# Trunk layers: SwiGLU block, attention and HGRN mixing, second SwiGLU block

A Trainium2 kernel in Tile, and a series of changes to it. Each change is traced through the code, then its result is given.

For each layer, trunk_step runs a SwiGLU block, mixing, the w_out projection and a second SwiGLU block, with the 576 columns held as two halves of 288. run_phase walks a list of weight items: w_dma loads a raw tile, w_split writes its whi/wlo pair, product multiplies it with the xh/xl operands (hh/hl for the down projection) into PSUM, and evac drains the result. While the pool resid is open, the pairs rotate over wp (WBUF slots) and st["xw"] (XBUF slots); mixing closes resid after item 7 and opens the pools hgrn, samp and prom instead. In mixing, side and rest pull the generators sample, prompt, hgrn and anorm step by step, so their instructions are interleaved with the projections. Tile derives waits from the accesses, from the slots of each tag and from memory that one pool takes over from a closed one.

## The inputs

The reference program's inputs, by name, type and shape:

~~~text
x_prompt: float32 [1, 512, 1024]
x_sample: float32 [8, 8, 1024]
cache_attn_k: float32 [2, 8, 2048, 8, 64]
cache_attn_v: float32 [2, 8, 2048, 8, 64]
state_hgrn: float32 [2, 8, 4, 128, 128]
ff1_pre_g: float32 [2, 1024]
ff1_w_gate: float32 [2, 1024, 2816]
ff1_w_up: float32 [2, 1024, 2816]
ff1_w_down: float32 [2, 2816, 1024]
ff1_post_g: float32 [2, 1024]
mix_pre_g: float32 [2, 1024]
w_in: float32 [2, 1024, 3584]
attn_norm_g: float32 [2, 512]
hgrn_lb_logits: float32 [2, 512]
hgrn_norm_g: float32 [2, 128]
w_out: float32 [2, 1024, 1024]
mix_post_g: float32 [2, 1024]
ff2_pre_g: float32 [2, 1024]
ff2_w_gate: float32 [2, 1024, 2816]
ff2_w_up: float32 [2, 1024, 2816]
ff2_w_down: float32 [2, 2816, 1024]
ff2_post_g: float32 [2, 1024]
~~~

## The kernel

This version passes the check below. Parts that the changes do not touch are left out, as marked.

~~~python
import math
from contextlib import ExitStack
import numpy as np
import concourse.bass as bass
import concourse.tile as tile
from concourse import mybir
from concourse._compat import with_exitstack
F32 = mybir.dt.float32
F32R = mybir.dt.float32r
U8 = mybir.dt.uint8
AF = mybir.ActivationFunctionType
ALU = mybir.AluOpType
AX = mybir.AxisListType
PSUM = bass.MemoryType.PSUM
DRAM = bass.MemoryType.DRAM
P = 128
D = 1024
NJ = 8
NF = 22
CHUNKS = ((0, 8), (8, 15), (15, 22))
H = 288
HP = 256
NB = 8
EPS = 1e-6
LAG = 3
GRP = 4
WBUF = 4
XBUF = 4
ZBUF = 2
ABUF = 2
KVB = 5
G_OFF = {}
_o = 0
for _n, _w in (("ff1_pre_g", 8), ("ff1_post_g", 8), ("mix_pre_g", 8), ("attn_norm_g", 4), ("hgrn_norm_g", 1),
               ("mix_post_g", 8), ("ff2_pre_g", 8), ("ff2_post_g", 8)):
    G_OFF[_n] = (_o, _w)
    _o += _w
G_W = _o
LEVELS = (1, 2, 4, 8, 16, 32, 64)
NLM = 5
@with_exitstack
def trunk_step(ctx: ExitStack, tc: tile.TileContext, a, L):
    nc = tc.nc
    pe, act, dve, pool, sp = nc.tensor, nc.scalar, nc.vector, nc.gpsimd, nc.sync
    def f(ap):
        return ap.bitcast(F32)
    cp = ctx.enter_context(tc.tile_pool(name="consts", bufs=1))
    wp = ctx.enter_context(tc.tile_pool(name="weights", bufs=1))
    xnp = ctx.enter_context(tc.tile_pool(name="normed", bufs=1))
    yp = ctx.enter_context(tc.tile_pool(name="ybuf", bufs=1))
    tp = ctx.enter_context(tc.tile_pool(name="temps", bufs=1))
    dp = ctx.enter_context(tc.tile_pool(name="spill", bufs=1, space=DRAM))
    ps_mm = ctx.enter_context(tc.tile_pool(name="ps_mm", bufs=2, space=PSUM))
    ps_hg = ctx.enter_context(tc.tile_pool(name="ps_hg", bufs=2, space=PSUM))
    items = []
    for l in range(L):
        ff = {}
        for w in (0, 1):
            ff[w] = []
            for k0, k1 in CHUNKS:
                for ft in range(k0, k1):
                    for gu in (0, 1):
                        ff[w].append((a["wgu"][l, w, ft, gu], NJ))
                for m in range(NJ):
                    ff[w].append((a["wd"][l, w, m, :, k0 * P:k1 * P], k1 - k0))
        items += ff[0]
        for m in range(28):
            items.append((a["w_in"][l, m], NJ))
# ... lines 69 to 73 left out
    def w_dma():
        i = st["dma"]
        if i >= len(items):
            return
        st["dma"] += 1
        src, k = items[i]
        raw[i] = wp.tile([P, NJ * P], F32, name="wraw", tag="wraw", bufs=2)
        if i == 0:
            return
        sp.dma_start(raw[i][:, :k * P], src)
    def w_split():
        i = st["split"]
        if i >= len(items):
            return
        while st["dma"] <= i:
            w_dma()
        st["split"] += 1
        n = items[i][1] * P
        pool_, nb = wp, WBUF
        if st["xw"] is not None:
            st["rot"] = (st["rot"] + 1) % (WBUF + XBUF)
            if st["rot"] >= WBUF:
                pool_, nb = st["xw"], XBUF
        whi[i] = pool_.tile([P, NJ * P], F32R, name="whi", tag="whi", bufs=nb)
        wlo[i] = pool_.tile([P, NJ * P], F32R, name="wlo", tag="wlo", bufs=nb)
# ... lines 99 to 103 left out
    def w_get(i):
        while st["split"] <= i:
            w_split()
    def w_ahead(i):
        while st["split"] <= min(i + 1, len(items) - 1):
            w_split()
        while st["dma"] < min(st["split"] + 2, len(items)):
            w_dma()
    def const(name, shape):
        return cp.tile(shape, F32, name=name)
# ... lines 114 to 119 left out
    lmask = cp.tile([P, NLM, 32], U8, name="lmask")
# ... lines 121 to 123 left out
    ones = cp.tile([P, 1], F32, name="ones")
    dve.memset(ones[:], 1.0)
    warm = cp.tile([P, 1], F32, name="warm")
# ... lines 127 to 129 left out
    nhalf = cp.tile([P, 4], F32, name="nhalf")
    dve.memset(nhalf[:], -0.5)
    def g_of(l, name):
        o, w = G_OFF[name]
        return gain[:, l, o:o + w]
# ... lines 135 to 137 left out
    lbm = cp.tile([P, 4], F32, name="lbm")
    lbe = cp.tile([P, L, 4], F32, name="lbe")
    lbs = cp.tile([P, 4], F32, name="lbs")
    fsc = cp.tile([P, L, 4], F32, name="fsc")
    fof = cp.tile([P, L, 4], F32, name="fof")
    nfs = cp.tile([P, L, 4], F32, name="nfs")
# ... lines 144 to 169 left out
    def tmp(name="tmp"):
        return tp.tile([P, H], F32, name=name, tag="tmp", bufs=6)
    def stats(acc, inv, out_psum=False, tag="rb"):
        s = ps_hg.tile([P, 512], F32, name="stat", tag="hg")
        for c in range(3):
            pe.matmul(s[:96, c:c + 1], acc[:, 96 * c:96 * c + 96], ones[:, 0:1], start=True, stop=True)
        sm = tp.tile([96, 4], F32, name="sm", tag="sm", bufs=2)
# ... lines 177 to 179 left out
        b = ps_hg.tile([P, 512], F32, name="bc", tag="hg")
# ... lines 181 to 184 left out
        rb = tp.tile([P, H], F32, name="rb", tag=tag, bufs=1)
        act.activation(rb[:], b[:, :H], AF.Copy)
        return rb[:]
    class Chain:
        def __init__(self, hf, gen):
            self.hf, self.jn, self.r, self.done = hf, 0, None, False
            self.gen = gen(self)
        def step(self):
            if not self.done:
                try:
                    next(self.gen)
                except StopIteration:
                    self.done = True
        def until(self, jn):
            while self.jn < jn and not self.done:
                self.step()
        def until_r(self):
            while self.r is None and not self.done:
                self.step()
    active = []
    def hook():
        for c in active[:]:
            c.step()
            if c.done:
                active.remove(c)
    xt, xh, xl, rn = [None, None], [None, None], [None, None], [None, None]
    def new_xn(hf):
        xh[hf] = xnp.tile([P, NJ, H], F32R, name=f"xh{hf}")
        xl[hf] = xnp.tile([P, NJ, H], F32R, name=f"xl{hf}")
    def square_acc(acc, v, j, eng):
        if j == 0:
            act.activation(acc[:], v, AF.Square)
        else:
            sq = tmp("sq")
            act.activation(sq[:], v, AF.Square)
            eng.tensor_tensor(acc[:], acc[:], sq[:], op=ALU.add)
    def new_acc(hf):
        return tp.tile([P, H], F32, name="acc", tag=f"acc{hf}", bufs=1)
    def split_pair(hf, gn, jp, x, gains=True):
        js = slice(2 * jp, 2 * jp + 2)
        if gains:
            for j in (2 * jp, 2 * jp + 1):
                act.activation(xh[hf][:, j, :], x[:, j, :], AF.Copy, scale=gn[:, j:j + 1])
                dve.scalar_tensor_tensor(xl[hf][:, j, :], x[:, j, :], gn[:, j:j + 1], f(xh[hf][:, j, :]),
                                         op0=ALU.mult, op1=ALU.subtract)
        else:
            act.activation(xh[hf][:, js, :], x[:, js, :], AF.Copy)
            dve.tensor_tensor(xl[hf][:, js, :], x[:, js, :], f(xh[hf][:, js, :]), op=ALU.subtract)
    def pair_stats(hf, x, sq, self):
        for jp in range(NJ // 2):
            js = slice(2 * jp, 2 * jp + 2)
            act.activation(sq[:, js, :], x[:, js, :], AF.Square)
            if jp:
                dve.tensor_tensor(sq[:, 0:2, :], sq[:, 0:2, :], sq[:, js, :], op=ALU.add)
        dve.tensor_tensor(sq[:, 0, :], sq[:, 0, :], sq[:, 1, :], op=ALU.add)
        self.r = rn[hf] = yield from stats(sq[:, 0, :], 1.0 / D, tag=f"rn{hf}")
    def start_chain(hf, gn):
        def gen(self):
            x = xt[hf]
            new_xn(hf)
            for jp in range(NJ // 2):
                split_pair(hf, gn, jp, x)
                self.jn += 2
                yield
            sq = yp.tile([P, NJ, H], F32, name=f"y{hf}")
            yield from pair_stats(hf, x, sq, self)
        return Chain(hf, gen)
    def block_chain(hf, y, yacc, gn, spill=None, out=None):
        def gen(self):
            x = xt[hf]
            yield
            rb = yield from stats(yacc, 1.0 / D)
            if gn is not None:
                new_xn(hf)
            last = gn is None and hf == 1
            for jp in (3, 0, 1, 2) if last else range(NJ // 2):
                js = slice(2 * jp, 2 * jp + 2)
                if last and jp == 3:
                    for j in (6, 7):
                        pool.tensor_tensor(y[:, j, :], y[:, j, :], rb, op=ALU.mult)
                        pool.tensor_tensor(x[:, j, :], x[:, j, :], y[:, j, :], op=ALU.add)
                    act.dma_start(out[:, js, :], x[:, js, :])
                    continue
                ins = dve.tensor_tensor(y[:, js, :], y[:, js, :], rb[:, None, :].to_broadcast([P, 2, H]), op=ALU.mult)
                if last:
                    tc.keep_in_program_order(ins)
                dve.tensor_tensor(x[:, js, :], x[:, js, :], y[:, js, :], op=ALU.add)
                if gn is not None:
                    yield
                    split_pair(hf, gn, jp, x)
                    self.jn += 2
                    yield
                else:
                    sp.dma_start(out[:, js, :], x[:, js, :])
                    yield
            if gn is None:
                return
            yield from pair_stats(hf, x, y, self)
            if spill is not None:
                yield
                sp.dma_start(spill, x[:])
        return Chain(hf, gen)
    late = []
    def flush_late():
        q = late[:]
        del late[:]
        for c in q:
            c()
    def product(group, order=None, chain=None):
# ... lines 294 to 297 left out
        for n, j in enumerate(order):
# ... lines 299 to 301 left out
            for ps, i, xhi, xlo in group:
# ... lines 303 to 305 left out
                pe.matmul(ps, wl[:, s], xhi[:, j, :], start=False, stop=(n == k - 1))
            if len(group) > 1 or n == k // 2 - 1:
                hook()
    def run_phase(n, operand, evac, chains, order=None, lag=LAG, side=None, on_done=None):
        i0 = st["next"]
        st["next"] += n
        def issue(idx, hf):
            group, tiles = [], []
            if idx[0] == 0:
                chains[hf].until(1)
            for i in idx:
                pst, xhi, xlo = operand(i, hf)
                group.append((pst[:, :H], i0 + i, xhi, xlo))
                tiles.append(pst)
            first = idx[0] == 0
            product(group, order if first else None, chains[hf] if first else None)
            flush_late()
            if hf == 0:
                w_ahead(i0 + idx[-1])
            else:
                w_ahead(i0 + idx[0])
            hook()
            if first:
                chains[hf].until_r()
            for i, pst in zip(idx, tiles):
                evac(i, hf, pst)
                if i == n - 1 and on_done is not None:
                    active.append(on_done(hf))
                if side is not None:
                    side(i, hf)
        g = list(range(GRP))
        issue(g, 0)
        issue(g, 1)
        for i in range(GRP, n):
            issue([i], 0)
            if i - lag >= GRP:
                issue([i - lag], 1)
        for i in range(max(GRP, n - lag), n):
            issue([i], 1)
        flush_late()
    def swiglu(l, w, chains, gp, mk_chain, side=None):
        with ExitStack() as es:
            hpool = es.enter_context(tc.tile_pool(name="hid", bufs=1))
            ps_gu = es.enter_context(tc.tile_pool(name="ps_gu", bufs=4, space=PSUM))
            sched = []
            for c, (k0, k1) in enumerate(CHUNKS):
                for ft in range(k0, k1):
                    sched += [("g", c, ft - k0), ("u", c, ft - k0)]
                for m in range(NJ):
                    sched.append(("d", c, m))
            n = len(sched)
            hh, hl, y, yacc, gate = {}, {}, {}, {}, {}
            for hf in (0, 1):
                yacc[hf] = None
            def operand(i, hf):
                kind, c, m = sched[i]
                if kind == "d":
                    return ps_mm.tile([P, 512], F32, name="mm", tag="mm"), hh[c, hf], hl[c, hf]
                if (c, hf) not in hh:
                    hh[c, hf] = hpool.tile([P, NJ, H], F32R, name=f"hh{hf}")
                    hl[c, hf] = hpool.tile([P, NJ, H], F32R, name=f"hl{hf}")
                if hf and i < 2:
                    return ps_mm.tile([P, 512], F32, name="mm", tag="mm"), xh[hf], xl[hf]
                return ps_gu.tile([P, 512], F32, name="gu", tag="gu"), xh[hf], xl[hf]
            def evac(i, hf, pst):
                kind, c, m = sched[i]
                ps = pst[:, :H]
                if kind == "g":
                    g = tmp("gate")
                    dve.tensor_tensor(g[:], ps, rn[hf], op=ALU.mult)
                    act.activation(g[:], g[:], AF.Silu)
                    pool.tensor_tensor(g[:], g[:], rn[hf], op=ALU.mult)
                    gate[hf] = g
                elif kind == "u":
                    h = tmp("hid")
                    dve.tensor_tensor(h[:], ps, gate[hf][:], op=ALU.mult)
                    act.activation(hh[c, hf][:, m, :], h[:], AF.Copy)
                    late.append(lambda: dve.tensor_tensor(hl[c, hf][:, m, :], h[:], f(hh[c, hf][:, m, :]),
                                                          op=ALU.subtract))
                else:
                    if hf not in y:
                        y[hf] = yp.tile([P, NJ, H], F32, name=f"y{hf}")
                    ym = y[hf][:, m, :]
                    if c == 0:
                        act.activation(ym, ps, AF.Copy)
                    else:
                        dve.tensor_tensor(ym, ps, ym, op=ALU.add)
                    if c == len(CHUNKS) - 1:
                        if m == 0:
                            yacc[hf] = new_acc(hf)
                            act.activation(yacc[hf][:], ym, AF.Square)
                        else:
                            square_acc(yacc[hf], ym, m, dve if m == NJ - 1 else pool)
                        act.activation(ym, ym, AF.Copy, scale=gp[:, m:m + 1])
            nxt = [None, None]
            def on_done(hf):
                nxt[hf] = mk_chain(hf, y[hf], yacc[hf])
                return nxt[hf]
            run_phase(n, operand, evac, chains, side=side, on_done=on_done)
        return nxt
    def mixing(l, chains, xpool_close, x_spill):
        o = [None, None]
        with ExitStack() as es:
            qp = es.enter_context(tc.tile_pool(name="qkv", bufs=1))
            aq = qp.tile([P, 4, 2, H], F32, name="aq")
            ak = qp.tile([P, 4, 2, H], F32, name="ak")
            vt = qp.tile([P, 4, 512], F32, name="vt")
            vts = qp.tile([64, 512], F32, name="vts")
            ps_sa = es.enter_context(tc.tile_pool(name="ps_sa", bufs=2, space=PSUM))
            ps_pr = es.enter_context(tc.tile_pool(name="ps_pr", bufs=2, space=PSUM))
            z = {}
            pools = {}
            flags = {"av": False}
            def o_tile(hf):
                if o[hf] is None:
                    o[hf] = yp.tile([P, NJ, H], F32, name=f"y{hf}")
                return o[hf]
            def operand(i, hf):
                if i < GRP:
                    pl, tg = ((ps_mm, "mm"), (ps_mm, "mm"), (ps_sa, "sa"), (ps_sa, "sa"))[i]
                    if hf and i >= 2:
                        pl, tg = ps_pr, "pr"
                else:
                    pl, tg = ps_mm, "mm"
                return pl.tile([P, 512], F32, name="mm", tag=tg), xh[hf], xl[hf]
            def zt(name, h):
                if (name, h) not in z:
                    z[name, h] = pools["hp"].tile([P, 2, H], F32, name=name, bufs=ZBUF)
                return z[name, h]
            def tok_major(src, hf, dst, dst_s, cols):
                ps = ps_pr.tile([P, 512], F32, name="tr", tag="pr")
                for q in range(2):
                    pe.transpose(ps[:, q * P:(q + 1) * P], src[:, q * P:(q + 1) * P], ident[:])
                pe.matmul(ps[32 * hf:32 * hf + 32, 2 * P:3 * P], src[:, HP:H], ident[:], start=True, stop=True,
                          tile_position=(0, 32 * hf))
                act.activation(dst[:, 2 * hf:2 * hf + 2, cols], ps[:, :HP].rearrange("p (a b) -> p a b", a=2), AF.Copy)
                act.activation(dst_s[32 * hf:32 * hf + 32, cols], ps[32 * hf:32 * hf + 32, 2 * P:3 * P], AF.Copy)
            def evac(i, hf, pst):
                ps = pst[:, :H]
                r = rn[hf]
                if i < 8:
                    dst = (aq if i < 4 else ak)[:, i % 4, hf, :]
                    dve.tensor_tensor(dst, ps, r, op=ALU.mult)
                    if i == 7 and hf == 1:
                        late.append(lambda: sp.dma_start(a["o_k"][l], ak[:]))
                    return
                t = tmp("z")
                if i < 12 or (i < 24 and i % 3 == 2):
                    dve.tensor_tensor(t[:], ps, r, op=ALU.mult)
                else:
                    dve.scalar_tensor_tensor(t[:], ps, 0.5, r, op0=ALU.mult, op1=ALU.mult)
                    th = tmp("th")
                    act.activation(th[:], t[:], AF.Tanh)
                if i < 12:
                    m = i - 8
                    sp.dma_start(a["o_v"][l, :, m, hf, :], t[:])
                    late.append(lambda: tok_major(t, hf, vt, vts, slice(m * P, (m + 1) * P)))
                    return
                h, kind = divmod(i - 12, 3) if i < 24 else (i - 24, 3)
                if hf == 0 and kind < 3 and h >= 2:
                    while stage[h - 2] < kind + 1:
                        drain()
                if kind == 0:
                    dve.tensor_scalar(zt("zf", h)[:, hf, :], th[:], fsc[:, l, h:h + 1], fof[:, l, h:h + 1],
                                      op0=ALU.mult, op1=ALU.add)
                    pool.tensor_scalar(zt("zk", h)[:, hf, :], th[:], nfs[:, l, h:h + 1], fsc[:, l, h:h + 1],
                                       op0=ALU.mult, op1=ALU.add)
                elif kind == 1:
                    dve.scalar_tensor_tensor(zt("zq", h)[:, hf, :], th[:], 1.0, t[:], op0=ALU.add, op1=ALU.mult)
                elif kind == 2:
                    if ("vh", h) not in z:
                        z["vh", h] = pools["hp"].tile([P, 4, P], F32, name="vh", bufs=ZBUF)
                        z["vhs", h] = pools["hp"].tile([64, P], F32, name="vhs", bufs=ZBUF)
                    late.append(lambda: tok_major(t, hf, z["vh", h], z["vhs", h], slice(0, P)))
                else:
                    dve.scalar_tensor_tensor(t[:], th[:], 1.0, t[:], op0=ALU.add, op1=ALU.mult)
                    gates.append((h, hf, t))
            gates = []
            left = [12, 12]
            gated = [0, 0]
            normed = [False, False]
            def gate_outputs():
                for h, hf, t in gates[:]:
                    if h in hg_done:
                        oh = o[hf][:, 4 + h, :]
                        dve.scalar_tensor_tensor(oh, t[:], g_of(l, "hgrn_norm_g"), oh, op0=ALU.mult, op1=ALU.mult)
                        gates.remove((h, hf, t))
                        gated[hf] += 1
            hg_done = set()
            stage = [0] * 4
            def pcol(t, c):
                return t[:, c // 2, (c % 2) * P:(c % 2) * P + P]
            def hgrn(h):
                hp = pools["hp"]
                zf, zk, zq = z["zf", h], z["zk", h], z["zq", h]
                vh, vhs = z["vh", h], z["vhs", h]
                while h and stage[h - 1] < 0.5:
                    yield
                A = hp.tile([P, 4, P], F32, name="A", bufs=ABUF)
                As = hp.tile([64, 64], F32, name="As", bufs=ABUF)
                pool.memset(A[:], 0.0)
                pool.memset(As[:], 0.0)
                A32 = hp.tile([P, 5, 32], F32, name="A32", bufs=ABUF)
                def blk(t, c, b, n):
                    return t[:, c // 2, (c % 2) * P + b * n:(c % 2) * P + b * n + n]
                def level_mm(samp):
                    ps = ps_hg.tile([P, 512], F32, name="lev", tag="hg")
                    for c in range(4):
                        for b in range(4):
                            pe.matmul(ps[32 * b:32 * b + 32, 32 * c:32 * c + 32], blk(zk, c, b, 32), blk(zq, c, b, 32),
                                      start=True, stop=True, tile_position=(0, 32 * b))
                    if samp:
                        for hf in (0, 1):
                            pe.matmul(ps[32 * hf:32 * hf + 32, P:P + 32], zk[:, hf, HP:H], zq[:, hf, HP:H],
                                      start=True, stop=True, tile_position=(0, 32 * hf))
                    return ps, ps[:, :P].rearrange("p (a b) -> p a b", b=32), ps[:64, P:P + 32]
# ... lines 522 to 527 left out
                for li, m in enumerate(LEVELS):
# ... lines 529 to 542 left out
                    elif m == 32:
                        ps = ps_hg.tile([P, 512], F32, name="lev", tag="hg")
# ... lines 545 to 551 left out
                    else:
                        ps = ps_hg.tile([P, 512], F32, name="lev", tag="hg")
# ... lines 554 to 557 left out
                    if samp:
# ... lines 559 to 568 left out
                        else:
                            d2 = hp.tile([P, nb], F32, name=f"d{2 * m}", bufs=2 if m == 4 else 1)
# ... lines 571 to 575 left out
                    else:
                        nb = HP // (2 * m)
                        d2 = hp.tile([P, 2, nb], F32, name=f"d{2 * m}", bufs=2 if m == 64 else 1)
# ... lines 579 to 590 left out
                stage[h] = 0.5
                while h and stage[h - 1] < 4:
                    yield
                s0 = hp.tile([P, NB, P], F32, name="s0")
                sp.dma_start(s0[:], a["s0"][l, h])
                kt = hp.tile([P, 4, P], F32, name="kt", tag="kt", bufs=1)
                kts = hp.tile([64, P], F32, name="kts")
                ps = ps_hg.tile([P, 512], F32, name="ktp", tag="hg")
# ... lines 599 to 601 left out
                ps = ps_hg.tile([P, 512], F32, name="ktps", tag="hg")
# ... lines 603 to 608 left out
                ps = ps_hg.tile([P, 512], F32, name="kv", tag="hg")
                for c in range(4):
                    pe.matmul(ps[:, c * P:(c + 1) * P], kt[:, c, :], vh[:, c, :], start=True, stop=True)
                S = hp.tile([P, 4, P], F32, name="S")
# ... lines 613 to 617 left out
                pos = ps_hg.tile([P, 512], F32, name="pos", tag="hg")
# ... lines 619 to 627 left out
                po = ps_hg.tile([P, 512], F32, name="po", tag="hg")
# ... lines 629 to 640 left out
                vm = hp.tile([64, 4, P], F32, name="vm", tag="kt", bufs=1)
                dve.tensor_tensor(vm[:], vhs[:, None, :].to_broadcast([64, 4, P]),
                                  bmask[:, :, None].to_broadcast([64, 4, P]), op=ALU.mult)
                for g in range(2):
                    ps = ps_hg.tile([P, 512], F32, name="snew", tag="hg")
# ... lines 646 to 659 left out
            def prompt_unit(p, i, alt):
                n = (i + 1) * P
                if alt == 1:
                    pl, tg = ps_sa, "sa"
                    S = pools["sp"].tile([P, 1344], F32, name="ss")
                    pt = pools["sp"].tile([P, 11, P], F32, name="pts")[:].rearrange("p a b -> p (a b)")
                elif alt == 2:
                    pl, tg = ps_mm, "mm"
                    S = pools["hp"].tile([P, NB, P], F32, name="s0")[:].rearrange("p a b -> p (a b)")
                    pt = [pools["hp"].tile([P, 4, P], F32, name="A", bufs=ABUF)[:].rearrange("p a b -> p (a b)") for _ in (0, 1)]
                else:
                    pl, tg = ps_pr, "pr"
                    S = pools["pp"].tile([P, 1024], F32, name="S")
                    pt = pools["pp"].tile([P, 1024], F32, name="pt")[:]
                S = {s: S[:, s * 512:s * 512 + n] for s in (0, 1)}
                pt = {s: pt[s][:, :n] if alt == 2 else pt[:, s * 512:s * 512 + n] for s in (0, 1)}
                mx = tp.tile([P, 4], F32, name="mx", tag="mx", bufs=4)
                pss = [pl.tile([P, 512], F32, name="psc", tag=tg) for _ in (0, 1)]
# ... lines 678 to 698 left out
                for s in (0, 1):
                    ps = pl.tile([P, 512], F32, name="ptp", tag=tg)
# ... lines 701 to 707 left out
                po = pl.tile([P, 512], F32, name="ppv", tag=tg)
# ... lines 709 to 715 left out
            def prompt(alt):
                while units:
                    p, i = units.pop(0)
                    yield from prompt_unit(p, i, alt)
                    left[i // 2] -= 1
            kvq = []
            kvs = {"n": 0}
            def kv_load():
# ... lines 724 to 728 left out
                t = pools["sp"].tile([P, 512], F32, name="kv", tag="kv", bufs=KVB)
# ... lines 730 to 736 left out
            def sample():
                spl = pools["sp"]
                qbd = spl.tile([P, NB, 4, 32], F32, name="qbd")
                pool.memset(qbd[:], 0.0)
                for s in (0, 1):
                    for hf in (0, 1):
                        for bb in (0, 1):
                            src = aq[64 * s:64 * s + 64, :, hf, HP:H].rearrange("q p (b t) -> q b p t", t=8)
                            c0 = 16 * bb + 8 * s
                            dve.tensor_copy(qbd[64 * s:64 * s + 64, 4 * hf + bb:4 * hf + 4:2, :, c0:c0 + 8],
                                            src[:, bb::2])
                for _ in range(KVB - 1):
                    kv_load()
                yield
                for bp in range(NB // 2):
                    S = spl.tile([P, 1344], F32, name="ss")
                    mx = tp.tile([P, 8], F32, name="smx", tag="smx", bufs=2)
                    def masked(ps, c0, n, bias, g, view=None):
                        out, src = S[:, c0:c0 + n], ps[:, :n]
                        if view:
                            out = out.rearrange("p (a b) -> p a b", b=view)
                            src = src.rearrange("p (a b) -> p a b", b=view)
                        dve.tensor_tensor_reduce(out=out, in0=src, in1=bias, scale=0.125, scalar=-3e38,
                                                 op0=ALU.add, op1=ALU.max, accum_out=mx[:, g:g + 1])
                    def scores(ps, c, bb, rhs):
                        for p in range(4):
                            pe.matmul(ps[32 * p:32 * p + 32, c], qbd[:, 2 * bp + bb, p, :], rhs(p),
                                      start=(bb == 0), stop=(bb == 1), tile_position=(0, 32 * p))
                    for g, (c0, c1) in enumerate(((0, 2), (2, 3), (3, 5))):
                        ps = ps_sa.tile([P, 512], F32, name="sc", tag="sa")
# ... lines 767 to 782 left out
                    ps = ps_sa.tile([P, 512], F32, name="scn", tag="sa")
# ... lines 784 to 790 left out
                    pt = spl.tile([P, 11, P], F32, name="pts")
                    for g in range(3):
                        ps = ps_sa.tile([P, 512], F32, name="ptps", tag="sa")
# ... lines 794 to 806 left out
                    for bb in (0, 1):
                        po = ps_sa.tile([P, 512], F32, name="pov", tag="sa")
                        for kt in range(11):
                            while kt == 10 and not flags["av"]:
                                yield
                            if kt < 10:
# ... lines 813 to 823 left out
                        yield
                        ps = ps_sa.tile([P, 512], F32, name="otr", tag="sa")
                        pe.transpose(ps[:, :P], ob, ident[:])
                        b = 2 * bp + bb
                        for s in (0, 1):
                            c0 = 16 * bb + 8 * s
                            src = ps[64 * s:64 * s + 64, :P].rearrange("q (p t) -> q p t", p=4)[:, :, c0:c0 + 8]
                            dst = o_tile(b // 4)[64 * s:64 * s + 64, 0:4, HP + 8 * (b % 4):HP + 8 * (b % 4) + 8]
                            act.activation(dst, src, AF.Copy)
                        left[b // 4] -= 1
                        yield
            def pull(g):
                try:
                    next(g)
                    return True
                except StopIteration:
                    return False
            hg = []
            smp, prm = [], []
            def pull_all(lst, k):
                for _ in range(k):
                    while lst and not pull(lst[0]):
                        lst.pop(0)
            def side(i, hf):
                if i == 7 and hf == 1:
                    for c in chains:
                        while not c.done:
                            c.step()
                    st["xw"] = None
                    xpool_close()
                    pools["hp"] = es.enter_context(tc.tile_pool(name="hgrn", bufs=1, side="right"))
                    pools["sp"] = es.enter_context(tc.tile_pool(name="samp", bufs=1))
                    pools["pp"] = es.enter_context(tc.tile_pool(name="prom", bufs=1))
                    smp.append(sample())
                if i < 8:
                    return
                if i == 11 and hf == 1:
                    flush_late()
                    flags["av"] = True
                    prm.append(prompt(0))
                pull_all(smp, 4)
                pull_hg(2)
                pull_all(prm, 2)
                pull_all(an, 1)
                gate_outputs()
                if 12 <= i < 24 and hf == 1 and i % 3 == 2:
                    flush_late()
                    hg.append(hgrn((i - 12) // 3))
            def drain():
                pull_hg(1)
                pull_all(smp, 2)
                pull_all(prm, 1)
            def pull_hg(k):
                for _ in range(k):
                    for g in hg[:2]:
                        if not pull(g):
                            hg.remove(g)
            oa_g = g_of(l, "attn_norm_g")
            def anorm(hf):
                while left[hf]:
                    yield
                acc = new_acc(hf)
                for j in range(4):
                    square_acc(acc, o[hf][:, j, :], j, pool)
                yield
                rb = yield from stats(acc, 1.0 / 512)
                yield
                for j in range(4):
                    dve.scalar_tensor_tensor(o[hf][:, j, :], o[hf][:, j, :], oa_g[:, j:j + 1], rb,
                                             op0=ALU.mult, op1=ALU.mult)
                normed[hf] = True
            an = [anorm(0), anorm(1)]
            def rest():
                if not smp and prm and not alt:
                    alt.append(prompt(1))
                if not hg and prm and not alt2 and tail["on"]:
                    alt2.append(prompt(2))
                pull_all(smp, 2)
                pull_all(prm, 1)
                pull_all(alt, 1)
                pull_all(alt2, 1)
                pull_hg(1)
                pull_all(an, 1)
                gate_outputs()
                flush_late()
            alt, alt2, tail = [], [], {"on": False}
            def o_chain(hf):
                def gen(self):
                    while not normed[hf] or gated[hf] < 4:
                        rest()
                    new_xn(hf)
                    for jp in range(4):
                        split_pair(hf, None, jp, o[hf], gains=False)
                        self.jn += 2
                        yield
                    self.r = True
                return Chain(hf, gen)
            oc = [o_chain(0), o_chain(1)]
            run_phase(28, operand, evac, chains, lag=0, side=side, on_done=lambda hf: oc[hf])
            tail["on"] = True
            while hg or prm or smp or alt or alt2 or an or gates:
                rest()
        return oc
    def w_out(l, chains, gp, mk_chain):
        y, yacc = {}, {}
        with tc.tile_pool(name="ps_wo", bufs=4, space=PSUM) as ps_wo:
            def operand(i, hf):
                if i < GRP:
                    return ps_wo.tile([P, 512], F32, name="wo", tag="wo"), xh[hf], xl[hf]
                return ps_mm.tile([P, 512], F32, name="mm", tag="mm"), xh[hf], xl[hf]
            def evac(i, hf, pst):
                ps = pst[:, :H]
                if i == 0:
                    y[hf] = yp.tile([P, NJ, H], F32, name=f"y{hf}")
                    yacc[hf] = new_acc(hf)
                square_acc(yacc[hf], ps, i, dve if i == NJ - 1 else pool)
                act.activation(y[hf][:, i, :], ps, AF.Copy, scale=gp[:, i:i + 1])
                if i == 3 and hf == 0:
                    act.activation(warm[:], y[hf][:, i, 0:1], AF.Silu)
            nxt = [None, None]
            def on_done(hf):
                nxt[hf] = mk_chain(hf, y[hf], yacc[hf])
                return nxt[hf]
            run_phase(NJ, operand, evac, chains, on_done=on_done)
        return nxt
    xs = ExitStack()
    def x_tiles():
        st["xw"] = xs.enter_context(tc.tile_pool(name="resid", bufs=1, side="right"))
        for hf in (0, 1):
            xt[hf] = st["xw"].tile([P, NJ, H], F32, name=f"x{hf}")
    def x_load(src, hf, q):
        sp.dma_start(xt[hf][:, 2 * q:2 * q + 2, :], src[:, 2 * q:2 * q + 2, :])
    x_tiles()
    w_dma()
    for q in (0, 1):
        c = slice(q * 4 * P, (q + 1) * 4 * P)
        sp.dma_start(raw[0][:, c], items[0][0][:, c])
        x_load(a["x"][0], 0, q)
    w_split()
    x_load(a["x"][0], 0, 2)
    x_load(a["x"][0], 0, 3)
    w_dma()
    x_load(a["x"][1], 1, 0)
    w_dma()
    for q in (1, 2, 3):
        x_load(a["x"][1], 1, q)
    chains = [start_chain(hf, g_of(0, "ff1_pre_g")) for hf in (0, 1)]
    active += chains
    def first(i, hf):
        if i == 8 and hf == 0:
            late_consts()
    for l in range(L):
        spill = [dp.tile([P, NJ, H], F32, name=f"xs{l}_{hf}") for hf in (0, 1)]
        chains = swiglu(l, 0, chains, g_of(l, "ff1_post_g"), lambda hf, y, acc: block_chain(
            hf, y, acc, g_of(l, "mix_pre_g"), spill=spill[hf][:]), side=first if l == 0 else None)
        oc = mixing(l, chains, xs.close, spill)
        x_tiles()
        for hf in (0, 1):
            for q in range(4):
                x_load(spill[hf], hf, q)
        chains = w_out(l, oc, g_of(l, "mix_post_g"), lambda hf, y, acc: block_chain(
            hf, y, acc, g_of(l, "ff2_pre_g")))
        chains = swiglu(l, 1, chains, g_of(l, "ff2_post_g"), lambda hf, y, acc: block_chain(
            hf, y, acc, g_of(l + 1, "ff1_pre_g") if l + 1 < L else None, out=a["o_y"][hf]))
    for c in chains:
        while not c.done:
            c.step()
    xs.close()
def _tiles(w):
    *b, K, M = w.shape
    n = len(b)
    t = w.reshape(*b, K // P, P, M // P, P)
    t = np.transpose(t, (*range(n), n + 2, n + 1, n, n + 3))
    return np.ascontiguousarray(t).reshape(*b, M // P, P, K)
def _cols(v):
    L = v.shape[0]
    return np.transpose(v.reshape(L, -1, P), (2, 0, 1))
def _cnt(dist):
    c = np.zeros(dist.shape, np.float64)
    for w, d in ((128, 1), (512, 4), (2048, 16)):
        c += (dist >= 0) & (dist <= w) & (dist % d == 0)
    with np.errstate(divide="ignore"):
        return np.where(c > 0, 8.0 * np.log(np.maximum(c, 1)), -1e30).astype(np.float32)
def _masks():
    c = {}
    c["ident"] = np.eye(P, dtype=np.float32)
    t, x = np.arange(P)[:, None], np.arange(512)[None, :]
    c["pbias"] = _cnt(t + 384 - x)
    row = np.arange(P)
    tq = 2048 + row[:, None] % 8
    c["sb_str"] = _cnt(tq - np.arange(8)[None, :])
    c["sb_rec"] = _cnt(tq - 1536 - np.arange(512)[None, :])
    j = np.arange(112)[None, :] - 48 - 8 * (row[:, None] // 16 % 2)
# ... lines 1017 to 1020 left out
    c["eye32"] = np.ascontiguousarray(np.tile(np.eye(32, dtype=np.float32), (4, 1)))
    c["bmask"] = (np.arange(64)[:, None] // 8 % 4 == np.arange(4)[None, :]).astype(np.float32)
    return c
def _pack(i):
    g = {}
    L = i["w_in"].shape[0]
# ... lines 1027 to 1047 left out
def _outs(L):
    return {"o_y": (2, P, NJ, H), "o_k": (L, P, 4, 2, H), "o_v": (L, P, 4, 2, H), "o_sp": (L, 4, P, P),
            "o_ss": (L, 4, P, NB, P)}
# ... lines 1051 to 1054 left out
    def kv(t):
        t = np.transpose(t, (0, 3, 4, 2, 1)).reshape(L, 2, H, 8, 64)
        return (np.ascontiguousarray(t[:, :, :HP]).reshape(L, 1, 2 * HP, 8, 64),
                np.ascontiguousarray(t[:, :, HP:]).reshape(L, NB, 8, 8, 64))
# ... lines 1059 to 1063 left out
def kernel(**inputs):
# ... lines 1065 to 1067 left out
    L = inp["w_in"].shape[0]
    nc = _bacc.Bacc("TRN2", target_bir_lowering=False, num_devices=1)
    arrays, aps = {}, {}
    for name, arr in _pack(inp).items():
        arrays["in_" + name] = arr
        aps[name] = nc.dram_tensor("in_" + name, arr.shape, mybir.dt.from_np(arr.dtype), kind="ExternalInput").ap()
    for name, shape in _outs(L).items():
        aps[name] = nc.dram_tensor("out_" + name, shape, F32, kind="ExternalOutput").ap()
    with tile.TileContext(nc) as tc:
        trunk_step(tc, aps, L)
    r = _run(nc, [arrays], core_ids=[0])
    return _unpack({n: r.results[0]["out_" + n] for n in _outs(L)}, L)
~~~

## The check

Each version is built for the chip and then run in the instruction-level simulator with its race detector on. The run must end, and the outputs must be finite and agree with the reference within bounds. A version can fail by a data race (a PSUM bank conflict among them), a semaphore race, a deadlock, NaN or inf, wrong values, a read of memory that it has not written, or a refusal by the build. The simulator fills memory that was never written with NaN and refuses most reads of bytes that still belong to an earlier tile. Tile gives a tile its slot at its first write; tiles of one tag take their slots in the order in which the code first writes them, while other ready work may be reordered; a deadlock over slots is found when the kernel is built.

## Change 1, to the kernel above

~~~diff
--- before.py
+++ after.py
@@ -24,11 +24,11 @@
 EPS = 1e-6
 LAG = 3
 GRP = 4
-WBUF = 4
-XBUF = 4
+WBUF = 3
+XBUF = 5
 ZBUF = 2
 ABUF = 2
-KVB = 5
+KVB = 9
 G_OFF = {}
 _o = 0
 for _n, _w in (("ff1_pre_g", 8), ("ff1_post_g", 8), ("mix_pre_g", 8), ("attn_norm_g", 4), ("hgrn_norm_g", 1),
@@ -976,7 +976,8 @@
         spill = [dp.tile([P, NJ, H], F32, name=f"xs{l}_{hf}") for hf in (0, 1)]
         chains = swiglu(l, 0, chains, g_of(l, "ff1_post_g"), lambda hf, y, acc: block_chain(
             hf, y, acc, g_of(l, "mix_pre_g"), spill=spill[hf][:]), side=first if l == 0 else None)
-        oc = mixing(l, chains, xs.close, spill)
+        with tc.manual_schedule(engines={mybir.EngineType.PE}):
+            oc = mixing(l, chains, xs.close, spill)
         x_tiles()
         for hf in (0, 1):
             for q in range(4):
~~~

The change sets WBUF to 3, XBUF to 5 and KVB to 9, and wraps the call of mixing in tc.manual_schedule for the PE engine. Two things are to be checked: whether each "tmp" slot kept by a tile in gates is freed without PE work placed after a matmul that waits on that slot, and whether three whi/wlo slots in wp hold every split weight still to be read.

evac appends to gates only for i >= 24, and run_phase reaches those items after items 8 to 23. The stop traced below comes earlier, so no gates entry takes part.

w_ahead splits mixing's item 8 in issue([7], 0), while st["xw"] is set. This is the 77th split, so st["rot"] is 4 or 5 from a start of −1 or 0, and the pair lies in resid. side(7, 1) closes resid and opens samp to the left. The printed tiles of weights, normed, ybuf, temps and qkv take at least 129,408 B per partition and resid 59,392 B. Of the 208 KiB the Trainium skill's SBUF page calls usable, at most 24,192 B remain; samp's qbd, ss, pts and nine kv need 33,536 B, so samp reaches into resid.

side(8, 0) emits sample's matmuls before the second-half product of item 8. samp waits for item 8's pair, the pair for that product, the product in PE order for sample's matmuls, and these for samp. Items 9, 10 and 11 keep the three whi slots of wp, so item 12's split never gets one.

Verdict: it deadlocks.

Result: the version deadlocked.

~~~text
DeadlockException: Deadlock detected!
Tile whi_5658 (needed by I-5660, InstActivation from kernel.py::101) is waiting for a slot of tag 'whi' (without tag= or offset=, a tile's tag is its name) of pool 'weights' (bufs=3); all of that tag's slots are held by whi_5229, whi_5394, whi_5534.
Tile wraw_5664 (needed by I-5665, InstDMACopy from kernel.py::83) is waiting for a slot of tag 'wraw' (without tag= or offset=, a tile's tag is its name) of pool 'weights' (bufs=2); all of that tag's slots are held by wraw_5400, wraw_5540.
If the tiles on a line above must be live at the same time, raise bufs= for their tag or give some of them another tag.
  line 1077, in kernel: with tile.TileContext(nc) as tc:
~~~

## Change 2, to the kernel above

~~~diff
--- before.py
+++ after.py
@@ -976,7 +976,8 @@
         spill = [dp.tile([P, NJ, H], F32, name=f"xs{l}_{hf}") for hf in (0, 1)]
         chains = swiglu(l, 0, chains, g_of(l, "ff1_post_g"), lambda hf, y, acc: block_chain(
             hf, y, acc, g_of(l, "mix_pre_g"), spill=spill[hf][:]), side=first if l == 0 else None)
-        oc = mixing(l, chains, xs.close, spill)
+        with tc.manual_schedule(engines={mybir.EngineType.PE}):
+            oc = mixing(l, chains, xs.close, spill)
         x_tiles()
         for hf in (0, 1):
             for q in range(4):
~~~

The change wraps the call of mixing in tc.manual_schedule for the PE engine and leaves all buffer counts as they were. Two things are to be checked: whether every ps_mm, ps_hg, ps_sa and ps_pr slot a matmul needs is released by work that depends only on earlier PE instructions, and whether the six "tmp" slots suffice while gates holds tiles that wait for hgrn.

A ps_mm tile is freed by evac's DVE multiply with rn[hf], and chains[hf].until_r() emits the stats matmuls behind rn[hf] before evac. The ps_sa and ps_pr tiles of the first group are freed the same way, so PSUM does not stop the early items. gates gets its first entry at i == 24, which lies beyond the stop below.

What decides is resid. w_ahead splits item 8 in issue([7], 0) as the 77th split; from a start of −1 or 0, st["rot"] is 4 or 5, not below WBUF, so its pair lies in resid. side(7, 1) closes resid and opens samp. Beside the printed tiles of the left pools (at least 137,600 B) and resid (51,200 B), at most 24,192 B of the usable 208 KiB (the Trainium skill's SBUF page) remain, and samp's qbd, ss, pts and five kv need 25,344 B.

samp therefore waits for item 8's pair. The pair waits for product(8, 1), which PE order holds behind the sample matmuls of side(8, 0), and these wait for samp. Items 9 to 12 keep all four whi slots; item 13 gets none.

Verdict: it deadlocks.

Result: the version deadlocked.

~~~text
DeadlockException: Deadlock detected!
Tile whi_5772 (needed by I-5774, InstActivation from kernel.py::101) is waiting for a slot of tag 'whi' (without tag= or offset=, a tile's tag is its name) of pool 'weights' (bufs=4); all of that tag's slots are held by whi_5229, whi_5386, whi_5526, whi_5650.
Tile wraw_5778 (needed by I-5779, InstDMACopy from kernel.py::83) is waiting for a slot of tag 'wraw' (without tag= or offset=, a tile's tag is its name) of pool 'weights' (bufs=2); all of that tag's slots are held by wraw_5532, wraw_5656.
If the tiles on a line above must be live at the same time, raise bufs= for their tag or give some of them another tag.
  line 1077, in kernel: with tile.TileContext(nc) as tc:
~~~

## Change 3, to the kernel above

~~~diff
--- before.py
+++ after.py
@@ -24,11 +24,11 @@
 EPS = 1e-6
 LAG = 3
 GRP = 4
-WBUF = 4
-XBUF = 4
+WBUF = 3
+XBUF = 5
 ZBUF = 2
 ABUF = 2
-KVB = 5
+KVB = 9
 G_OFF = {}
 _o = 0
 for _n, _w in (("ff1_pre_g", 8), ("ff1_post_g", 8), ("mix_pre_g", 8), ("attn_norm_g", 4), ("hgrn_norm_g", 1),
~~~

The change lowers WBUF from 4 to 3, raises XBUF from 4 to 5 and raises KVB from 5 to 9. Two things are to be checked: whether the whi/wlo slots in wp and st["xw"] still hold all weights that a group of GRP items reads together, also where xpool_close and x_tiles change the rotation, and whether the samp pool with nine kv tiles fits in SBUF beside the other open pools.

WBUF + XBUF stays 8, so while st["xw"] is set eight consecutive splits take eight different slots. A group reads four items and w_ahead splits one more: five; single items with lag=3 keep items i − 3 to i + 1, also five. After xpool_close every split goes to wp, and mixing issues single items with lag=0, so items i and i + 1 use two of three slots. Its last w_ahead also puts w_out's item 0 into wp. x_tiles then resumes the rotation after 77 steps: from a start of −1 or 0 the next values are 5, 6, 7, 0 or 6, 7, 0, 1. Items 1 to 4 add at most two pairs, so wp holds at most three. Each layer makes 152 steps, 19 full turns, so later layers repeat this.

A kv tile is 2,048 B per partition; four more add 8,192 B to samp. One whi and one wlo fewer in wp free 2 × 4,096 B. samp is open only while resid is closed, so the sum in mixing is unchanged. Elsewhere the pair merely moves from weights to resid, and that sum is unchanged too.

Verdict: it passes the check.

Result: the version passed the check.

## Change 4, to the kernel above

This one passes the check and is taken as given; a later change starts from it.

~~~diff
--- before.py
+++ after.py
@@ -7,6 +7,7 @@
 from concourse._compat import with_exitstack
 F32 = mybir.dt.float32
 F32R = mybir.dt.float32r
+END = 1
 U8 = mybir.dt.uint8
 AF = mybir.ActivationFunctionType
 ALU = mybir.AluOpType
@@ -481,6 +482,7 @@
                     dve.scalar_tensor_tensor(t[:], th[:], 1.0, t[:], op0=ALU.add, op1=ALU.mult)
                     gates.append((h, hf, t))
             gates = []
+            man = ExitStack()
             left = [12, 12]
             gated = [0, 0]
             normed = [False, False]
@@ -921,8 +923,11 @@
             oc = [o_chain(0), o_chain(1)]
             run_phase(28, operand, evac, chains, lag=0, side=side, on_done=lambda hf: oc[hf])
             tail["on"] = True
+            if END == 0:
+                man.close()
             while hg or prm or smp or alt or alt2 or an or gates:
                 rest()
+            man.close()
         return oc
     def w_out(l, chains, gp, mk_chain):
         y, yacc = {}, {}
~~~

## Change 5, on top of change 4

~~~diff
--- before.py
+++ after.py
@@ -450,6 +450,8 @@
                     if i == 7 and hf == 1:
                         late.append(lambda: sp.dma_start(a["o_k"][l], ak[:]))
                     return
+                while i >= 24 and len(gates) >= 3:
+                    rest()
                 t = tmp("z")
                 if i < 12 or (i < 24 and i % 3 == 2):
                     dve.tensor_tensor(t[:], ps, r, op=ALU.mult)
@@ -860,6 +862,7 @@
                 if i < 8:
                     return
                 if i == 11 and hf == 1:
+                    man.enter_context(tc.manual_schedule(engines={mybir.EngineType.PE}))
                     flush_late()
                     flags["av"] = True
                     prm.append(prompt(0))
~~~

The change enters tc.manual_schedule for the PE engine into man at i == 11 of the second half, and makes evac call rest from i == 24 on while gates holds three or more entries. Two things are to be checked: whether the "tmp" tiles held by gates can be released by PE work emitted before the matmuls that depend on them, and whether rest called inside evac always shrinks gates.

`while i >= 24 and len(gates) >= 3:` stands before `t = tmp("z")`. On leaving it, gates holds at most two tiles, and t and th make four of six "tmp" slots; side(23, 1) has already flushed the z tiles kept by late. An entry is released by gate_outputs after hgrn(h), and rest emits both here, ahead of the next item's matmuls in PE order. Inside run_phase rest takes no ps_mm slot, because alt2 needs tail["on"], so the item's unread ps_mm tile blocks nothing.

One call of rest steps hg[:2] once and need not shrink gates; the loop repeats it. All four hgrn generators are appended, in order of h, by i == 23, and their operands come from items up to 23. In the printed lines hgrn(h) waits only on stage[h - 1], whose generator stands before it in hg, so the front one always advances and its entries leave.

The order starts only in side(11, 1), when both products of item 8, the last to read weights in the closed resid pool, are already emitted outside it.

Verdict: it passes the check.

Result: the version passed the check.

## Change 6, to the kernel above

~~~diff
--- before.py
+++ after.py
@@ -7,6 +7,7 @@
 from concourse._compat import with_exitstack
 F32 = mybir.dt.float32
 F32R = mybir.dt.float32r
+END = 1
 U8 = mybir.dt.uint8
 AF = mybir.ActivationFunctionType
 ALU = mybir.AluOpType
@@ -449,6 +450,8 @@
                     if i == 7 and hf == 1:
                         late.append(lambda: sp.dma_start(a["o_k"][l], ak[:]))
                     return
+                while i >= 24 and len(gates) >= 3:
+                    rest()
                 t = tmp("z")
                 if i < 12 or (i < 24 and i % 3 == 2):
                     dve.tensor_tensor(t[:], ps, r, op=ALU.mult)
@@ -976,7 +979,8 @@
         spill = [dp.tile([P, NJ, H], F32, name=f"xs{l}_{hf}") for hf in (0, 1)]
         chains = swiglu(l, 0, chains, g_of(l, "ff1_post_g"), lambda hf, y, acc: block_chain(
             hf, y, acc, g_of(l, "mix_pre_g"), spill=spill[hf][:]), side=first if l == 0 else None)
-        oc = mixing(l, chains, xs.close, spill)
+        with tc.manual_schedule(engines={mybir.EngineType.PE}):
+            oc = mixing(l, chains, xs.close, spill)
         x_tiles()
         for hf in (0, 1):
             for q in range(4):
~~~

The change wraps the whole call of mixing in tc.manual_schedule for the PE engine and makes evac call rest from i == 24 on while gates holds three or more entries. Two things are to be checked: whether PE program order before i == 12 leaves every PSUM slot releasable by earlier instructions, and whether the bound on gates keeps a "tmp" slot obtainable without later PE work.

Before i == 12 a ps_mm tile is freed by evac's multiply with rn[hf], whose stats matmuls until_r() emits first; tok_major's ps_pr tile is freed by two ACT copies of matmuls just emitted. PSUM closes no circle there.

The new loop leaves at most two tiles in gates, so t and th make four of six "tmp" slots. It acts only from i == 24, however, and PE stops earlier.

Item 8 is split in issue([7], 0), the 77th split, with st["rot"] at 4 or 5 from a start of −1 or 0, so its whi/wlo lie in resid. side(7, 1) closes resid and opens samp. Of the usable 208 KiB (the Trainium skill's SBUF page), the left pools' printed tiles, at least 137,600 B, and resid's 51,200 B leave at most 24,192 B; samp's 25,344 B run into resid. side(8, 0) emits sample's matmuls, which need samp; samp needs item 8's pair released; that needs product(8, 1), which PE order keeps behind those matmuls. Items 9 to 12 stay unread in wp's four whi slots, and item 13's split waits forever.

Verdict: it deadlocks.

Result: the version deadlocked.

~~~text
DeadlockException: Deadlock detected!
Tile whi_5772 (needed by I-5774, InstActivation from kernel.py::102) is waiting for a slot of tag 'whi' (without tag= or offset=, a tile's tag is its name) of pool 'weights' (bufs=4); all of that tag's slots are held by whi_5229, whi_5386, whi_5526, whi_5650.
Tile wraw_5778 (needed by I-5779, InstDMACopy from kernel.py::84) is waiting for a slot of tag 'wraw' (without tag= or offset=, a tile's tag is its name) of pool 'weights' (bufs=2); all of that tag's slots are held by wraw_5532, wraw_5656.
If the tiles on a line above must be live at the same time, raise bufs= for their tag or give some of them another tag.
  line 1080, in kernel: with tile.TileContext(nc) as tc:
~~~
